# A change to a kernel

A Trainium2 kernel in Tile. Each change is traced through the code before it is run; then its result is given, and at the end why.

## The reference

~~~python
import numpy as np
def setup_inputs():
    B, S, D = 8, 8192, 512
    return {
        "x": np.random.randn(B, S, D).astype(np.float32),
        "lengths": np.random.randint(16, S, size=(B,)).astype(np.int64),
        "w": np.random.randn(D, D).astype(np.float32),
    }
def reference(x, lengths, w):
    B, S, D = x.shape
    pos = np.arange(S)[None, :, None]
    mask = (pos < lengths[:, None, None]).astype(np.float32)
    masked = x * mask
    cs = np.cumsum(masked, axis=1)
    midpoints = (lengths // 2).clip(0)
    b_idx = np.arange(B)
    mid_features = cs[b_idx, midpoints, :]
    return np.matmul(mid_features[:, None, :], w).squeeze(1).astype(np.float32)
import numpy as _np_drawn
_drawn = setup_inputs
def setup_inputs():
    _np_drawn.random.seed(118111574)
    return _drawn()
~~~

## The kernel

This version passes the check below.

~~~python
from contextlib import ExitStack
import concourse.bass as bass
import concourse.tile as tile
from concourse import mybir
from concourse._compat import with_exitstack
F32 = mybir.dt.float32
I32 = mybir.dt.int32
ALU = mybir.AluOpType
AX = mybir.AxisListType
P = 128
@with_exitstack
def kernel_body(
    ctx: ExitStack,
    tc: tile.TileContext,
    x: bass.AP,
    lengths: bass.AP,
    w: bass.AP,
    out: bass.AP,
):
    nc = tc.nc
    ctx.enter_context(nc.allow_non_contiguous_dma(reason="lengths"))
    ctx.enter_context(nc.allow_low_precision(reason="whole numbers below 2**24"))
    B, S, D = x.shape
    U = 8
    KC = D // P
    R = 3
    UB = S // U
    TOP, HEAD = 64, 256
    FRONT = 2
    FB = B // FRONT
    FU, BU = FB * (HEAD - TOP) // P, FB * TOP // P
    HU = HEAD // U
    C = -(-B * (S // 2 // U + 1 - HU) // P)
    C1 = 2
    FAR = 1 << 17
    IDLE = 2
    HALF = 2
    UH = U // HALF
    xu = x.rearrange("b (q u) d -> (b q) (u d)", u=U)
    xh = x.rearrange("b (q u) d -> (b q) (u d)", u=UH)
    lens_words = lengths.tensor.reshape([B]).bitcast(I32).ap().rearrange("(o t) -> o t", o=1)
    ctx.enter_context(tc.tile_critical(no_gpsimd_drain=True))
    def sb(name, shape, dt=F32):
        return ctx.enter_context(nc.sbuf_tensor(name, shape, dt))
    def ps(name, shape):
        return ctx.enter_context(nc.psum_tensor(name, shape, F32))
    def sem(name):
        return tc.alloc_semaphore(name)
    xt = sb("xt", [P, R, U * D])
    xl = sb("xl", [P, HALF, UH * D])
    wt = sb("wt", [P, KC, D])
    lens = sb("lens", [1, 2 * B], I32)
    xb = sb("xb", [P, FRONT, BU * D])
    l16 = sb("l16", [1, B], I32)
    l2 = sb("l2", [1, B], I32)
    mm_ = sb("mm_", [1, B])
    row = sb("row", [1, 2 * (B + 1)])
    row2 = sb("row2", [1, 2 * B])
    up_i = sb("up_i", [1, 1], I32)
    count = sb("count", [1, 1], I32)
    zero = sb("zero", [1, D], mybir.dt.bfloat16)
    ones = sb("ones", [1, P])
    p4 = sb("p4", [P, 1], I32)
    base = sb("base", [P, 1], I32)
    rank = sb("rank", [P, 1])
    q_i = sb("q_i", [P, C], I32)
    v_i = sb("v_i", [P, C * U], I32)
    v_i2 = sb("v_i2", [P, FU + BU, FB], I32)
    h_f = sb("h_f", [P, FB], I32)
    off = sb("off", [P, FB])
    v_h = sb("v_h", [P, FU + BU, FB])
    v8 = sb("v8", [P, C * U])
    z = sb("z", [P, C, B + 2])
    ge = sb("ge", [P, C, B + 1])
    idx = sb("idx", [P, C], I32)
    idx_h = sb("idx_h", [P, 1], I32)
    early = sb("early", [P, C, U, B])
    wc = sb("wc", [P, C, U * B])
    ww = sb("ww", [P, (R * U + FRONT * BU) * B])
    pick_i = sb("pick_i", [P, KC, B], I32)
    pick = sb("pick", [P, KC, B])
    now = sb("now", [P, R], I32)
    wl = sb("wl", [P, U * B])
    fold = sb("fold", [P, B])
    s_sb = sb("s_sb", [P, D])
    c_sb = sb("c_sb", [P, P])
    mf_sb = sb("mf_sb", [P, KC, B])
    o_sb = sb("o_sb", [P, D // 2])
    s_ps = ps("s_ps", [P, D])
    c_ps = ps("c_ps", [P, P])
    mf_ps = ps("mf_ps", [P, KC * B])
    o_ps = ps("o_ps", [P, P])
    bc_ps = ps("bc_ps", [P, D])
    b2_ps = ps("b2_ps", [P, D])
    idle_ps = ps("idle_ps", [P, D])
    s_full = [sem(f"full{k}") for k in range(R)]
    s_front = [sem(f"front{k}") for k in range(FRONT)]
    s_last = [sem(f"last{k}") for k in range(HALF)]
    s_back = [sem(f"back{k}") for k in range(FRONT)]
    s_w = [sem(f"w{k}") for k in range(3)]
    s_len, s_out, s_pool, s_dve, s_pe, s_done, s_wr, s_rdy, s_zero, s_act, s_wl, s_now = (
        sem(n) for n in ("len", "out", "pool", "dve", "pe", "done", "wr", "rdy", "zero", "act", "wl", "now"))
    END = "gather_end"
    HALVES = [slice(0, D // 2), slice(D // 2, D)]
    QUARTERS = [slice(0, D // 2, 2), slice(1, D // 2, 2), slice(2 * P, 3 * P), slice(3 * P, D)]
    W_AT = (0, 2, 3)
    def weights_of(s):
        return ww[:, s * U * B:(s + 1) * U * B]
    def weights_by_rows(at, n):
        return ww[:, at * B:(at + n) * B].rearrange("p (u b) -> p u b", b=B)
    def ring(eng, name, left, body):
        for s in range(R):
            with nc.body(f"{name}_0_{s}", valid_engines=[eng.engine]):
                eng.br_cmp(left, s, f"{name}_1_{s}", f"{name}_end", "IS_GT")
            with nc.body(f"{name}_1_{s}", valid_engines=[eng.engine]):
                body(s)
                if s == R - 1:
                    eng.reg_sub(left, left, R)
                eng.br(f"{name}_0_{(s + 1) % R}")
    def sync(sp):
        left = sp.alloc_register("left_sp")
        full = sp.alloc_register("full_sp")
        have = sp.alloc_register("have_sp")
        sp.reg_mov(full, 16)
        sp.reg_mov(have, 1)
        sp.wait_ge(s_dve, marks["front"])
        sp.load(left, count[:])
        sp.reg_add(left, left, FRONT - 1)
        for f in range(FRONT):
            sp.wait_ge(s_front[f], 16)
            if f == 0:
                sp.wait_ge(s_zero, 1)
            sp.sem_inc(s_rdy, 1)
        sp.br(f"sy_0_{FRONT}")
        def relay(s):
            sp.wait_ge(s_wr, have)
            sp.wait_ge(s_full[s], full)
            sp.sem_inc(s_rdy, 1)
            sp.reg_add(have, have, 1)
            if s == FRONT - 1:
                sp.reg_add(full, full, 16)
        ring(sp, "sy", left, relay)
        with nc.body("sy_end", valid_engines=[sp.engine]):
            sp.wait_ge(s_dve, marks["out"])
            store(sp, 0)
            sp.wait_ge(s_out, 32)
            sp.br(END)
    def scalar(act):
        act.memzero(xt[:, :FRONT, FU * D:]).then_inc(s_zero, 1)
        act.memzero(xl[:]).then_inc(s_zero, 1)
        left = act.alloc_register("left_act")
        turn = act.alloc_register("turn_act")
        act.wait_ge(s_dve, marks["w0"])
        act.copy(out=weights_of(FRONT), in_=wc[:, 0]).then_inc(s_wr, 1)
        act.load(left, count[:])
        act.reg_sub(left, left, 1)
        last = act.snap(left)
        act.mul(out=idx_h[:], in_=idx[:, bass.ds(last, 1)], mul=float(HALF)).then_inc(s_wl, 1)
        act.wait_ge(s_dve, marks["w"])
        act.copy(out=wl[:], in_=wc[:, bass.ds(last, 1)].rearrange("p c e -> p (c e)"),
                 ).then_inc(s_wl, 1)
        act.reg_sub(left, left, 1)
        act.reg_mov(turn, 1)
        act.br("ac_0_0")
        def weigh(s):
            act.wait_ge(s_done, turn)
            c = act.snap(turn)
            act.copy(out=now[:, s:s + 1], in_=idx[:, bass.ds(c, 1)]).then_inc(s_now, 1)
            act.copy(out=weights_of(s), in_=wc[:, bass.ds(c, 1)].rearrange("p c e -> p (c e)"),
                     ).then_inc(s_wr, 1)
            act.reg_add(turn, turn, 1)
        ring(act, "ac", left, weigh)
        with nc.body("ac_end", valid_engines=[act.engine]):
            act.wait_ge(s_pe, 6)
            for j in range(2):
                act.copy(out=o_sb[64:64 + B, j * P:(j + 1) * P],
                         in_=o_ps[64 + 32 * j:64 + 32 * j + B, :P]).then_inc(s_act, 1)
            act.wait_ge(s_act, 2)
            store(act, 1)
            act.br(END)
    def store(eng, g):
        eng.dma_start(out=out[:, HALVES[g]], in_=o_sb[64 * g:64 * g + B]).then_inc(s_out, 16)
    def gpsimd(pool):
        for k in range(4):
            pool.iota(base[32 * k:32 * k + 32], pattern=[[0, 1]],
                      base=64 * (k % 2) + 8 * (k // 2) + 63 * 8 * k,
                      channel_multiplier=16).then_inc(s_pool, 1)
        pool.wait_ge(s_pool, 4)
        pool.iota(v_i2[:, :FU], pattern=[[2, FU], [-(FU // 2), FB]], base=2 * TOP,
                  channel_multiplier=FU // 2)
        pool.iota(v_i2[:, FU:], pattern=[[2, BU], [-(BU // 2), FB]], base=0,
                  channel_multiplier=BU // 2)
        pool.iota(q_i[:], pattern=[[P, C]], base=0, channel_multiplier=0).then_inc(s_pool, 1)
        pool.iota(v_i[:], pattern=[[P * U, C], [1, U]], base=HEAD, channel_multiplier=0)
        pool.iota(pick_i[:], pattern=[[-32, KC], [-1, B]], base=0, channel_multiplier=1,
                  ).then_inc(s_pool, 1)
        def fetch(to, units, at, n, full, skip=0):
            pool.indirect_dma_start(
                out=to, out_offset=None, in_=units,
                in_offset=bass.IndirectOffsetOnAxis(ap=at, axis=0),
                element_offset=skip, bounds_check=n - 1, oob_is_err=False).then_inc(full, 16)
        left = pool.alloc_register("left_pool")
        pool.wait_ge(s_dve, marks["idx"])
        fetch(xt[:, FRONT], xu, idx[:, :1], B * UB, s_full[FRONT])
        pool.wait_ge(s_dve, marks["count"])
        pool.load(left, count[:])
        pool.reg_sub(left, left, 2)
        pool.br("gp_one")
        with nc.body("gp_one", valid_engines=[pool.engine]):
            pool.br_cmp(left, 0, "gp_two", "gp_end", "IS_GT")
        with nc.body("gp_two", valid_engines=[pool.engine]):
            pool.wait_ge(s_done, 1)
            fetch(xt[:, 0], xu, idx[:, 1:2], B * UB, s_full[0])
            pool.sem_inc(s_now, -1)._wait_ge(s_now, 1)
            pool.br("gp_0_1")
        def gather(s):
            pool.sem_inc(s_now, -1)._wait_ge(s_now, 1)
            fetch(xt[:, s], xu, now[:, s:s + 1], B * UB, s_full[s])
        ring(pool, "gp", left, gather)
        with nc.body("gp_end", valid_engines=[pool.engine]):
            pool.wait_ge(s_zero, 2)
            pool.wait_ge(s_wl, 1)
            for h in range(HALF):
                fetch(xl[:, h], xh, idx_h[:], B * S // UH, s_last[h], h * UH * D)
            for f in range(FRONT):
                pool.dma_start(out=xb[:, f], in_=x[FB * f:FB * (f + 1), :TOP].rearrange(
                    "b (q u) d -> q b (u d)", u=BU)).then_inc(s_back[f], 16)
            pool.dma_start(out=wt[:, :2], in_=w[HALVES[0]].rearrange("(p k) d -> p k d", k=2),
                           ).then_inc(s_w[0], 16)
            for k in (2, 3):
                pool.dma_start(out=wt[:, k], in_=w[QUARTERS[k]]).then_inc(s_w[k - 1], 16)
            pool.drain()
            pool.br(END)
    marks = {}
    done = [0]
    def vector(dve):
        def step(do, *args, wait=True, **kw):
            if done[0] and wait:
                dve.wait_ge(s_dve, done[0])
            do(*args, **kw).then_inc(s_dve, 1)
            done[0] += 1
        def fill(t, value):
            step(dve.memset, t, float(value), wait=False)
        def mark(name):
            marks[name] = done[0]
        tt = dve.tensor_tensor
        ts = dve.tensor_scalar
        stt = dve.scalar_tensor_tensor
        fill(ones[:], 1)
        fill(zero[:], 0)
        fill(row[:, :1], 0)
        fill(row[:, B + 1:B + 2], HU)
        fill(row[:, 2 * B + 1:], FAR)
        mark("ones")
        dve.wait_ge(s_len, 16)
        step(ts, out=l16[:], in0=lens[:, ::2], scalar1=4, scalar2=None,
             op0=ALU.logical_shift_right)
        step(ts, out=mm_[:], in0=l16[:], scalar1=float(1 - HU), scalar2=0.0, op0=ALU.add,
             op1=ALU.max)
        step(dve.tensor_tensor_scan, out=row[:, 1:B + 1], data0=ones[:, :B], data1=mm_[:],
             initial=0.0, op0=ALU.mult, op1=ALU.add)
        step(ts, out=row[:, B + 2:2 * B + 1], in0=mm_[:, :B - 1], scalar1=-1.0, scalar2=float(UB),
             op0=ALU.mult, op1=ALU.add)
        mark("row")
        dve.wait_ge(s_pool, 5)
        step(ts, out=p4[:], in0=v_i2[:, FU, :1], scalar1=2, scalar2=None,
             op0=ALU.logical_shift_right)
        step(stt, out=rank[:], in0=p4[:], scalar=-63.0, in1=base[:], op0=ALU.mult, op1=ALU.add)
        step(ts, out=z[:, :, B + 1], in0=q_i[:], scalar1=rank[:], scalar2=None, op0=ALU.add)
        dve.wait_ge(s_pe, 1)
        def over_batches(t, a, n):
            return t.unsqueeze(1).to_broadcast((P, a, n))
        step(tt, out=ge[:], in0=z[:, :, B + 1:].to_broadcast((P, C, B + 1)),
             in1=over_batches(bc_ps[:, :B + 1], C, B + 1), op=ALU.is_ge)
        step(tt, out=z[:, :, :B + 1], in0=ge[:],
             in1=over_batches(bc_ps[:, B + 1:2 * B + 2], C, B + 1), op=ALU.mult)
        step(dve.tensor_reduce, out=idx[:], in_=z[:], axis=AX.X, op=ALU.add)
        mark("idx")
        step(ts, out=l2[:], in0=lens[:, ::2], scalar1=1, scalar2=None, op0=ALU.logical_shift_right)
        step(stt, out=row2[:, :B], in0=l2[:], scalar=1.0, in1=lens[:, ::2], op0=ALU.add,
             op1=ALU.min)
        step(stt, out=row2[:, B:], in0=row[:, :B], scalar=float(U), in1=row2[:, :B],
             op0=ALU.mult, op1=ALU.add)
        mark("row2")
        step(ts, out=up_i[:], in0=row[:, B:B + 1], scalar1=1.0, scalar2=float(P - 1), op0=ALU.max,
             op1=ALU.add)
        step(ts, out=count[:], in0=up_i[:], scalar1=7, scalar2=None, op0=ALU.logical_shift_right)
        mark("count")
        fill(ww[:], 0)
        step(ts, out=h_f[:], in0=v_i2[:, FU], scalar1=FB - 1, scalar2=None, op0=ALU.bitwise_and)
        step(ts, out=off[:], in0=h_f[:], scalar1=0, scalar2=float(FAR), op0=ALU.not_equal,
             op1=ALU.mult)
        step(stt, out=v_h[:], in0=v_i2[:], scalar=0.5, in1=over_batches(off[:], FU + BU, FB),
             op0=ALU.mult, op1=ALU.add)
        dve.wait_ge(s_pe, 2)
        rows, ends = b2_ps[:, :B], b2_ps[:, B:2 * B]
        for at, n, v in ([(f * U, FU, 0) for f in range(FRONT)]
                         + [(R * U + f * BU, BU, FU) for f in range(FRONT)]):
            f = (at // U if v == 0 else (at - R * U) // BU)
            mine = slice(FB * f, FB * (f + 1))
            step(tt, out=weights_by_rows(at, n)[:, :, mine], in0=v_h[:, v:v + n],
                 in1=over_batches(rows[:, mine], n, FB), op=ALU.is_lt, wait=(at == 0))
            if v == 0:
                mark("front")
        dve.wait_ge(s_pool, 6)
        step(stt, out=v8[:], in0=rank[:].to_broadcast((P, C * U)), scalar=float(U), in1=v_i[:],
             op0=ALU.mult, op1=ALU.add)
        def weights(a, e):
            n = e - a
            step(tt, out=early[:, a:e].rearrange("p c u b -> p (c u) b"),
                 in0=v8[:, a * U:e * U].unsqueeze(2).to_broadcast((P, n * U, B)),
                 in1=over_batches(ends, n * U, B), op=ALU.is_lt)
            step(tt, out=wc[:, a:e].rearrange("p c (u b) -> p c u b", b=B), in0=early[:, a:e],
                 in1=ge[:, a:e, :B].unsqueeze(2).to_broadcast((P, n, U, B)), op=ALU.mult)
        weights(0, C1)
        mark("w0")
        weights(C1, C)
        mark("w")
        step(ts, out=pick[:], in0=pick_i[:], scalar1=0, scalar2=None, op0=ALU.is_equal)
        step(dve.tensor_reduce, out=fold[:], in_=pick[:].rearrange("p k b -> p b k"), axis=AX.X,
             op=ALU.add)
        mark("back")
        dve.wait_ge(s_pe, 3)
        for at in HALVES:
            step(dve.tensor_copy, out=s_sb[:, at], in_=s_ps[:, at])
        mark("s")
        dve.wait_ge(s_pe, 4)
        step(dve.tensor_copy, out=c_sb[:], in_=c_ps[:])
        mark("c")
        dve.wait_ge(s_pe, 5)
        step(dve.tensor_copy, out=mf_sb[:].rearrange("p k m -> p (k m)"), in_=mf_ps[:])
        mark("mf")
        dve.wait_ge(s_pe, 6)
        for j in range(2):
            step(dve.tensor_copy, out=o_sb[:B, j * P:(j + 1) * P], in_=o_ps[32 * j:32 * j + B, :P],
                 wait=False)
        mark("out")
        dve.br(END)
    def tensor(pe):
        def add(to, j, weights, rows):
            return pe.matmul(to[32 * j:32 * j + weights.shape[1], :rows.shape[1]], lhsT=weights,
                             rhs=rows, start=False, stop=False, skip_group_check=True,
                             tile_position=(0, 32 * j))
        def clear(to, width):
            pe.matmul(to[:, :width], lhsT=zero[:, :P], rhs=zero[:, :width], start=True, stop=False,
                      skip_group_check=True)
        left = pe.alloc_register("left_pe")
        with nc.body("pe_0", valid_engines=[pe.engine]):
            pe.wait_ge(s_dve, marks["ones"])
            for name, to, of in (("row", bc_ps, row), ("row2", b2_ps, row2)):
                pe.wait_ge(s_dve, marks[name])
                pe.matmul(to[:, :of.shape[1]], lhsT=ones[:], rhs=of[:], start=True, stop=True,
                          ).then_inc(s_pe, 1)
                if name == "row":
                    clear(s_ps, D)
            pe.wait_ge(s_dve, marks["front"])
            pe.load(left, count[:])
            pe.reg_add(left, left, FRONT - 1)
            pe.br("pe_2_0")
        def idle():
            for _ in range(IDLE):
                pe.matmul(idle_ps[:FB], lhsT=v_h[:, 0], rhs=rank[:].to_broadcast((P, D)),
                          start=True, stop=True, skip_group_check=True)
        def slabs(weights, rows, n):
            for u in range(n):
                mm = add(s_ps, u % 4, weights[:, u * B:(u + 1) * B], rows[:, u * D:(u + 1) * D])
            return mm
        def chunk(s):
            pe.sem_inc(s_rdy, -1)._wait_ge(s_rdy, 1)
            slabs(weights_of(s), xt[:, s], U).then_inc(s_done, 1)
        for s in range(R):
            with nc.body(f"pe_0_{s}", valid_engines=[pe.engine]):
                pe.br_cmp(left, s, f"pe_1_{s}", "pe_end", "IS_GT")
            with nc.body(f"pe_1_{s}", valid_engines=[pe.engine]):
                idle()
                pe.br(f"pe_2_{s}")
            with nc.body(f"pe_2_{s}", valid_engines=[pe.engine]):
                chunk(s)
                if s == R - 1:
                    pe.reg_sub(left, left, R)
                pe.br(f"pe_0_{(s + 1) % R}")
        with nc.body("pe_end", valid_engines=[pe.engine]):
            pe.wait_ge(s_dve, marks["back"])
            for to, width in ((o_ps, P), (c_ps, P), (mf_ps, KC * B)):
                clear(to, width)
            pe.wait_ge(s_wl, 2)
            for h in range(HALF):
                pe.wait_ge(s_last[h], 16)
                mm = slabs(wl[:, h * UH * B:(h + 1) * UH * B], xl[:, h], UH)
            mm.then_inc(s_pe, 1)
            def back(f):
                pe.wait_ge(s_back[f], 16)
                for u in range(BU):
                    at = (R * U + f * BU + u) * B
                    for j, cols in enumerate(QUARTERS):
                        mm = add(c_ps, j, ww[:, at:at + B],
                                 xb[:, f, u * D + cols.start:u * D + cols.stop:cols.step])
                if f == FRONT - 1:
                    mm.then_inc(s_pe, 1)
            back(0)
            for k, at in enumerate(QUARTERS):
                if k == 2:
                    back(1)
                if k in (0, 2):
                    pe.wait_ge(s_dve, marks["s"] - 1 + k // 2)
                pe.matmul(mf_ps[:, B * k:B * (k + 1)], lhsT=s_sb[:, at], rhs=fold[:], start=False,
                          stop=False, skip_group_check=True)
            pe.wait_ge(s_dve, marks["c"])
            pe.matmul(mf_ps[:], lhsT=c_sb[:], rhs=pick[:].rearrange(
                "p k m -> p (k m)"), start=False, stop=True, skip_group_check=True,
                ).then_inc(s_pe, 1)
            pe.wait_ge(s_dve, marks["mf"])
            for k in range(KC):
                if k in W_AT:
                    pe.wait_ge(s_w[W_AT.index(k)], 16)
                for j in range(4):
                    mm = add(o_ps, j, mf_sb[:, k], wt[:, k, j * P:(j + 1) * P])
            mm.then_inc(s_pe, 1)
            pe.br(END)
    programs = [(nc.vector, vector, "dv"), (nc.sync, sync, "sy"), (nc.scalar, scalar, "ac"),
                (nc.gpsimd, gpsimd, "gp")]
    for f in range(FRONT):
        nc.sync.dma_start(out=xt[:, f, :FU * D], in_=x[FB * f:FB * (f + 1), TOP:HEAD].rearrange(
            "b (q u) d -> q b (u d)", u=FU)).then_inc(s_front[f], 16)
    nc.scalar.dma_start(out=lens[:], in_=lens_words).then_inc(s_len, 16)
    nc.tensor.br("pe_0")
    for eng, program, name in programs:
        eng.br(f"{name}_0")
    for eng, program, name in programs:
        with nc.body(f"{name}_0", valid_engines=[eng.engine]):
            program(eng)
    tensor(nc.tensor)
    nc.switch_bb(END)
_INS = ['x', 'lengths', 'w']
_OUTS = [((8, 512), 'float32')]
def kernel(**inputs):
    import numpy as _np
    import concourse.bacc as _bacc
    import concourse.tile as _tile
    from concourse import mybir as _mybir
    from concourse.bass_utils import run_bass_kernel_spmd as _run
    nc = _bacc.Bacc("TRN2", target_bir_lowering=False, num_devices=1)
    arrays, args = {}, []
    for name in _INS:
        a = _np.ascontiguousarray(inputs[name])
        if a.dtype.kind in "iu":
            a = a.astype(_np.int64)
        arrays[f"in_{name}_dram"] = a
        args.append(nc.dram_tensor(f"in_{name}_dram", a.shape, _mybir.dt.from_np(a.dtype), kind="ExternalInput").ap())
    for i, (shape, dtype) in enumerate(_OUTS):
        dt = _mybir.dt.from_np(_np.dtype(dtype))
        args.append(nc.dram_tensor(f"out_{i}_dram", shape, dt, kind="ExternalOutput").ap())
    with _tile.TileContext(nc) as tc:
        kernel_body(tc, *args)
    r = _run(nc, [arrays], core_ids=[0])
    got = tuple(r.results[0][f"out_{i}_dram"] for i in range(len(_OUTS)))
    return got[0]
~~~

## The check

Each version is built for the chip and then run in the instruction-level simulator with its race detector on. The run must end, and the outputs must be finite and agree with the reference within bounds. A version can fail by a data race, a semaphore race, a deadlock, NaN or inf, wrong values, a read of memory that it has not written, or a refusal by the build. The simulator fills memory that was never written with NaN and refuses most reads of bytes that still belong to an earlier tile. Tile gives a tile its slot at its first write; tiles of one tag take their slots in the order in which the code first writes them, while other ready work may be reordered; a deadlock over slots is found when the kernel is built. The race detector takes semaphore waits and drains, with what follows from them, as order. Queue order serves between TensorE's matmuls and transposes, except in the row-tile case below; on another engine it does not order a compute instruction's write after an earlier compute instruction's read, whatever the distance. It also counts as data races, when nothing orders them, two engines on one PSUM bank and 32-partition quadrant, reads included; two matmuls from different row tiles of one tiling mode into one bank and quadrant; and two Pool instructions in which different Q7 cores both read or both write the same 16 partitions, the cores being counted from each operand's start partition. A wait on an engine's compute instruction covers its earlier compute instructions. Most reads of SBUF or PSUM bytes last written under another tensor's name are refused, padding included.

## Change 1, to the kernel above

~~~diff
--- before.py
+++ after.py
@@ -21,19 +21,18 @@
     ctx.enter_context(nc.allow_non_contiguous_dma(reason="lengths"))
     ctx.enter_context(nc.allow_low_precision(reason="whole numbers below 2**24"))
     B, S, D = x.shape
-    U = 8
+    U = 16
     KC = D // P
-    R = 3
+    R = 2
     UB = S // U
     TOP, HEAD = 64, 256
-    FRONT = 2
-    FB = B // FRONT
-    FU, BU = FB * (HEAD - TOP) // P, FB * TOP // P
+    FRONT = B * (HEAD - TOP) // P
+    PARTS = 2
+    BU = B * TOP // P // PARTS
     HU = HEAD // U
     C = -(-B * (S // 2 // U + 1 - HU) // P)
-    C1 = 2
     FAR = 1 << 17
-    IDLE = 2
+    IDLE = 4
     HALF = 2
     UH = U // HALF
     xu = x.rearrange("b (q u) d -> (b q) (u d)", u=U)
@@ -47,40 +46,46 @@
     def sem(name):
         return tc.alloc_semaphore(name)
     xt = sb("xt", [P, R, U * D])
-    xl = sb("xl", [P, HALF, UH * D])
+    xl = sb("xl", [P, U * D])
     wt = sb("wt", [P, KC, D])
     lens = sb("lens", [1, 2 * B], I32)
-    xb = sb("xb", [P, FRONT, BU * D])
+    xb = sb("xb", [P, PARTS, BU * D])
+    none = sb("none", [1, B])
     l16 = sb("l16", [1, B], I32)
     l2 = sb("l2", [1, B], I32)
     mm_ = sb("mm_", [1, B])
     row = sb("row", [1, 2 * (B + 1)])
-    row2 = sb("row2", [1, 2 * B])
+    row2 = sb("row2", [1, 2 * B + 1])
     up_i = sb("up_i", [1, 1], I32)
     count = sb("count", [1, 1], I32)
     zero = sb("zero", [1, D], mybir.dt.bfloat16)
     ones = sb("ones", [1, P])
     p4 = sb("p4", [P, 1], I32)
-    base = sb("base", [P, 1], I32)
-    rank = sb("rank", [P, 1])
-    q_i = sb("q_i", [P, C], I32)
+    at_i = sb("at_i", [P, C], I32)
     v_i = sb("v_i", [P, C * U], I32)
-    v_i2 = sb("v_i2", [P, FU + BU, FB], I32)
-    h_f = sb("h_f", [P, FB], I32)
-    off = sb("off", [P, FB])
-    v_h = sb("v_h", [P, FU + BU, FB])
-    v8 = sb("v8", [P, C * U])
+    r_i = sb("r_i", [P, FRONT + PARTS * BU, B], I32)
+    h_f = sb("h_f", [P, B], I32)
+    off = sb("off", [P, B])
+    r_f = sb("r_f", [P, FRONT + PARTS * BU, B])
+    v_f = sb("v_f", [P, C * U])
     z = sb("z", [P, C, B + 2])
     ge = sb("ge", [P, C, B + 1])
     idx = sb("idx", [P, C], I32)
-    idx_h = sb("idx_h", [P, 1], I32)
     early = sb("early", [P, C, U, B])
     wc = sb("wc", [P, C, U * B])
-    ww = sb("ww", [P, (R * U + FRONT * BU) * B])
+    wr = sb("wr", [P, R * U * B])
+    now = sb("now", [P, R], I32)
+    at_l = sb("at_l", [P, HALF])
+    ge_l = sb("ge_l", [P, HALF, B + 1])
+    z_l = sb("z_l", [P, HALF, B + 1])
+    sum_l = sb("sum_l", [P, HALF])
+    idx_l = sb("idx_l", [P, HALF], I32)
+    v_l = sb("v_l", [P, HALF, UH])
+    early_l = sb("early_l", [P, HALF, UH, B])
+    wl = sb("wl", [P, U, B])
+    wb = sb("wb", [P, PARTS * BU, B])
     pick_i = sb("pick_i", [P, KC, B], I32)
     pick = sb("pick", [P, KC, B])
-    now = sb("now", [P, R], I32)
-    wl = sb("wl", [P, U * B])
     fold = sb("fold", [P, B])
     s_sb = sb("s_sb", [P, D])
     c_sb = sb("c_sb", [P, P])
@@ -94,20 +99,17 @@
     b2_ps = ps("b2_ps", [P, D])
     idle_ps = ps("idle_ps", [P, D])
     s_full = [sem(f"full{k}") for k in range(R)]
-    s_front = [sem(f"front{k}") for k in range(FRONT)]
     s_last = [sem(f"last{k}") for k in range(HALF)]
-    s_back = [sem(f"back{k}") for k in range(FRONT)]
+    s_back = [sem(f"back{k}") for k in range(PARTS)]
     s_w = [sem(f"w{k}") for k in range(3)]
-    s_len, s_out, s_pool, s_dve, s_pe, s_done, s_wr, s_rdy, s_zero, s_act, s_wl, s_now = (
-        sem(n) for n in ("len", "out", "pool", "dve", "pe", "done", "wr", "rdy", "zero", "act", "wl", "now"))
+    s_front, s_len, s_out, s_pool, s_dve, s_pe, s_done, s_wr, s_rdy, s_zero, s_act, s_now = (
+        sem(n) for n in ("front", "len", "out", "pool", "dve", "pe", "done", "wr", "rdy", "zero", "act", "now"))
     END = "gather_end"
     HALVES = [slice(0, D // 2), slice(D // 2, D)]
     QUARTERS = [slice(0, D // 2, 2), slice(1, D // 2, 2), slice(2 * P, 3 * P), slice(3 * P, D)]
     W_AT = (0, 2, 3)
     def weights_of(s):
-        return ww[:, s * U * B:(s + 1) * U * B]
-    def weights_by_rows(at, n):
-        return ww[:, at * B:(at + n) * B].rearrange("p (u b) -> p u b", b=B)
+        return wr[:, s * U * B:(s + 1) * U * B]
     def ring(eng, name, left, body):
         for s in range(R):
             with nc.body(f"{name}_0_{s}", valid_engines=[eng.engine]):
@@ -125,53 +127,49 @@
         sp.reg_mov(have, 1)
         sp.wait_ge(s_dve, marks["front"])
         sp.load(left, count[:])
-        sp.reg_add(left, left, FRONT - 1)
-        for f in range(FRONT):
-            sp.wait_ge(s_front[f], 16)
-            if f == 0:
-                sp.wait_ge(s_zero, 1)
-            sp.sem_inc(s_rdy, 1)
-        sp.br(f"sy_0_{FRONT}")
+        sp.reg_sub(left, left, 1)
+        sp.wait_ge(s_zero, 1)
+        sp.wait_ge(s_front, 16)
+        sp.sem_inc(s_rdy, HALF)
+        sp.br("sy_0_0")
         def relay(s):
             sp.wait_ge(s_wr, have)
             sp.wait_ge(s_full[s], full)
             sp.sem_inc(s_rdy, 1)
             sp.reg_add(have, have, 1)
-            if s == FRONT - 1:
+            if s == R - 1:
                 sp.reg_add(full, full, 16)
         ring(sp, "sy", left, relay)
         with nc.body("sy_end", valid_engines=[sp.engine]):
+            sp.wait_ge(s_dve, marks["wl"])
+            for h in range(HALF):
+                sp.wait_ge(s_last[h], 16)
+                sp.sem_inc(s_rdy, 1)
             sp.wait_ge(s_dve, marks["out"])
             store(sp, 0)
-            sp.wait_ge(s_out, 32)
             sp.br(END)
     def scalar(act):
-        act.memzero(xt[:, :FRONT, FU * D:]).then_inc(s_zero, 1)
-        act.memzero(xl[:]).then_inc(s_zero, 1)
+        act.memzero(xl[:, FRONT * D:]).then_inc(s_zero, 1)
         left = act.alloc_register("left_act")
         turn = act.alloc_register("turn_act")
-        act.wait_ge(s_dve, marks["w0"])
-        act.copy(out=weights_of(FRONT), in_=wc[:, 0]).then_inc(s_wr, 1)
+        act.wait_ge(s_dve, marks["w"])
+        for s in range(R):
+            act.copy(out=weights_of(s), in_=wc[:, s]).then_inc(s_wr, 1)
         act.load(left, count[:])
-        act.reg_sub(left, left, 1)
-        last = act.snap(left)
-        act.mul(out=idx_h[:], in_=idx[:, bass.ds(last, 1)], mul=float(HALF)).then_inc(s_wl, 1)
-        act.wait_ge(s_dve, marks["w"])
-        act.copy(out=wl[:], in_=wc[:, bass.ds(last, 1)].rearrange("p c e -> p (c e)"),
-                 ).then_inc(s_wl, 1)
-        act.reg_sub(left, left, 1)
+        act.reg_sub(left, left, 1 + R)
         act.reg_mov(turn, 1)
         act.br("ac_0_0")
         def weigh(s):
             act.wait_ge(s_done, turn)
             c = act.snap(turn)
-            act.copy(out=now[:, s:s + 1], in_=idx[:, bass.ds(c, 1)]).then_inc(s_now, 1)
-            act.copy(out=weights_of(s), in_=wc[:, bass.ds(c, 1)].rearrange("p c e -> p (c e)"),
+            act.copy(out=now[:, s:s + 1], in_=idx[:, bass.ds(c + (R - 1), 1)]).then_inc(s_now, 1)
+            act.copy(out=weights_of(s),
+                     in_=wc[:, bass.ds(c + (R - 1), 1)].rearrange("p c e -> p (c e)"),
                      ).then_inc(s_wr, 1)
             act.reg_add(turn, turn, 1)
         ring(act, "ac", left, weigh)
         with nc.body("ac_end", valid_engines=[act.engine]):
-            act.wait_ge(s_pe, 6)
+            act.wait_ge(s_pe, 7)
             for j in range(2):
                 act.copy(out=o_sb[64:64 + B, j * P:(j + 1) * P],
                          in_=o_ps[64 + 32 * j:64 + 32 * j + B, :P]).then_inc(s_act, 1)
@@ -181,55 +179,60 @@
     def store(eng, g):
         eng.dma_start(out=out[:, HALVES[g]], in_=o_sb[64 * g:64 * g + B]).then_inc(s_out, 16)
     def gpsimd(pool):
+        pool.iota(r_i[:, FRONT:], pattern=[[B * TOP // PARTS, PARTS], [B, BU], [-BU, B]], base=0,
+                  channel_multiplier=BU).then_inc(s_pool, 1)
+        pool.wait_ge(s_pool, 1)
         for k in range(4):
-            pool.iota(base[32 * k:32 * k + 32], pattern=[[0, 1]],
+            pool.iota(at_i[32 * k:32 * k + 32], pattern=[[P, C]],
                       base=64 * (k % 2) + 8 * (k // 2) + 63 * 8 * k,
                       channel_multiplier=16).then_inc(s_pool, 1)
-        pool.wait_ge(s_pool, 4)
-        pool.iota(v_i2[:, :FU], pattern=[[2, FU], [-(FU // 2), FB]], base=2 * TOP,
-                  channel_multiplier=FU // 2)
-        pool.iota(v_i2[:, FU:], pattern=[[2, BU], [-(BU // 2), FB]], base=0,
-                  channel_multiplier=BU // 2)
-        pool.iota(q_i[:], pattern=[[P, C]], base=0, channel_multiplier=0).then_inc(s_pool, 1)
-        pool.iota(v_i[:], pattern=[[P * U, C], [1, U]], base=HEAD, channel_multiplier=0)
+        pool.wait_ge(s_pool, 5)
+        pool.iota(r_i[:, :FRONT], pattern=[[B, FRONT], [-FRONT, B]], base=B * TOP,
+                  channel_multiplier=FRONT)
         pool.iota(pick_i[:], pattern=[[-32, KC], [-1, B]], base=0, channel_multiplier=1,
                   ).then_inc(s_pool, 1)
-        def fetch(to, units, at, n, full, skip=0):
+        def fetch(to, units, at, n, full):
             pool.indirect_dma_start(
                 out=to, out_offset=None, in_=units,
                 in_offset=bass.IndirectOffsetOnAxis(ap=at, axis=0),
-                element_offset=skip, bounds_check=n - 1, oob_is_err=False).then_inc(full, 16)
+                bounds_check=n - 1, oob_is_err=False).then_inc(full, 16)
         left = pool.alloc_register("left_pool")
-        pool.wait_ge(s_dve, marks["idx"])
-        fetch(xt[:, FRONT], xu, idx[:, :1], B * UB, s_full[FRONT])
         pool.wait_ge(s_dve, marks["count"])
         pool.load(left, count[:])
-        pool.reg_sub(left, left, 2)
-        pool.br("gp_one")
-        with nc.body("gp_one", valid_engines=[pool.engine]):
-            pool.br_cmp(left, 0, "gp_two", "gp_end", "IS_GT")
-        with nc.body("gp_two", valid_engines=[pool.engine]):
-            pool.wait_ge(s_done, 1)
-            fetch(xt[:, 0], xu, idx[:, 1:2], B * UB, s_full[0])
-            pool.sem_inc(s_now, -1)._wait_ge(s_now, 1)
-            pool.br("gp_0_1")
+        pool.reg_sub(left, left, 1)
+        pool.wait_ge(s_dve, marks["idx"])
+        pool.br("gp_a_0")
+        for c in range(R):
+            with nc.body(f"gp_a_{c}", valid_engines=[pool.engine]):
+                pool.br_cmp(left, c, f"gp_b_{c}", "gp_rows", "IS_GT")
+            with nc.body(f"gp_b_{c}", valid_engines=[pool.engine]):
+                fetch(xt[:, c], xu, idx[:, c:c + 1], B * UB, s_full[c])
+                pool.br(f"gp_a_{c + 1}" if c + 1 < R else "gp_rows")
+        with nc.body("gp_rows", valid_engines=[pool.engine]):
+            pool.iota(v_i[:], pattern=[[P * U, C], [1, U]], base=HEAD, channel_multiplier=0,
+                      ).then_inc(s_pool, 1)
+            pool.reg_sub(left, left, R)
+            pool.br("gp_0_0")
         def gather(s):
             pool.sem_inc(s_now, -1)._wait_ge(s_now, 1)
             fetch(xt[:, s], xu, now[:, s:s + 1], B * UB, s_full[s])
         ring(pool, "gp", left, gather)
         with nc.body("gp_end", valid_engines=[pool.engine]):
-            pool.wait_ge(s_zero, 2)
-            pool.wait_ge(s_wl, 1)
+            pool.wait_ge(s_pe, 3)
+            pool.wait_ge(s_dve, marks["idx_l"])
             for h in range(HALF):
-                fetch(xl[:, h], xh, idx_h[:], B * S // UH, s_last[h], h * UH * D)
-            for f in range(FRONT):
-                pool.dma_start(out=xb[:, f], in_=x[FB * f:FB * (f + 1), :TOP].rearrange(
+                fetch(xl[:, h * UH * D:(h + 1) * UH * D], xh, idx_l[:, h:h + 1], B * S // UH,
+                      s_last[h])
+            for f in range(PARTS):
+                rows = slice(f * TOP // PARTS, (f + 1) * TOP // PARTS)
+                pool.dma_start(out=xb[:, f], in_=x[:, rows].rearrange(
                     "b (q u) d -> q b (u d)", u=BU)).then_inc(s_back[f], 16)
             pool.dma_start(out=wt[:, :2], in_=w[HALVES[0]].rearrange("(p k) d -> p k d", k=2),
                            ).then_inc(s_w[0], 16)
             for k in (2, 3):
                 pool.dma_start(out=wt[:, k], in_=w[QUARTERS[k]]).then_inc(s_w[k - 1], 16)
             pool.drain()
+            pool.wait_ge(s_out, 32)
             pool.br(END)
     marks = {}
     done = [0]
@@ -248,89 +251,102 @@
         stt = dve.scalar_tensor_tensor
         fill(ones[:], 1)
         fill(zero[:], 0)
+        fill(none[:], 0)
         fill(row[:, :1], 0)
         fill(row[:, B + 1:B + 2], HU)
         fill(row[:, 2 * B + 1:], FAR)
         mark("ones")
+        dve.wait_ge(s_pool, 1)
+        step(ts, out=p4[:], in0=r_i[:, FRONT, :1], scalar1=3, scalar2=None,
+             op0=ALU.logical_shift_right)
+        dve.wait_ge(s_pool, 5)
+        step(stt, out=z[:, :, B + 1], in0=p4[:].to_broadcast((P, C)), scalar=-63.0, in1=at_i[:],
+             op0=ALU.mult, op1=ALU.add)
         dve.wait_ge(s_len, 16)
-        step(ts, out=l16[:], in0=lens[:, ::2], scalar1=4, scalar2=None,
+        step(ts, out=l16[:], in0=lens[:, ::2], scalar1=5, scalar2=None,
              op0=ALU.logical_shift_right)
-        step(ts, out=mm_[:], in0=l16[:], scalar1=float(1 - HU), scalar2=0.0, op0=ALU.add,
+        step(stt, out=mm_[:], in0=l16[:], scalar=float(1 - HU), in1=none[:], op0=ALU.add,
              op1=ALU.max)
         step(dve.tensor_tensor_scan, out=row[:, 1:B + 1], data0=ones[:, :B], data1=mm_[:],
              initial=0.0, op0=ALU.mult, op1=ALU.add)
         step(ts, out=row[:, B + 2:2 * B + 1], in0=mm_[:, :B - 1], scalar1=-1.0, scalar2=float(UB),
              op0=ALU.mult, op1=ALU.add)
         mark("row")
-        dve.wait_ge(s_pool, 5)
-        step(ts, out=p4[:], in0=v_i2[:, FU, :1], scalar1=2, scalar2=None,
-             op0=ALU.logical_shift_right)
-        step(stt, out=rank[:], in0=p4[:], scalar=-63.0, in1=base[:], op0=ALU.mult, op1=ALU.add)
-        step(ts, out=z[:, :, B + 1], in0=q_i[:], scalar1=rank[:], scalar2=None, op0=ALU.add)
-        dve.wait_ge(s_pe, 1)
-        def over_batches(t, a, n):
-            return t.unsqueeze(1).to_broadcast((P, a, n))
-        step(tt, out=ge[:], in0=z[:, :, B + 1:].to_broadcast((P, C, B + 1)),
-             in1=over_batches(bc_ps[:, :B + 1], C, B + 1), op=ALU.is_ge)
-        step(tt, out=z[:, :, :B + 1], in0=ge[:],
-             in1=over_batches(bc_ps[:, B + 1:2 * B + 2], C, B + 1), op=ALU.mult)
-        step(dve.tensor_reduce, out=idx[:], in_=z[:], axis=AX.X, op=ALU.add)
-        mark("idx")
-        step(ts, out=l2[:], in0=lens[:, ::2], scalar1=1, scalar2=None, op0=ALU.logical_shift_right)
-        step(stt, out=row2[:, :B], in0=l2[:], scalar=1.0, in1=lens[:, ::2], op0=ALU.add,
-             op1=ALU.min)
-        step(stt, out=row2[:, B:], in0=row[:, :B], scalar=float(U), in1=row2[:, :B],
-             op0=ALU.mult, op1=ALU.add)
-        mark("row2")
         step(ts, out=up_i[:], in0=row[:, B:B + 1], scalar1=1.0, scalar2=float(P - 1), op0=ALU.max,
              op1=ALU.add)
         step(ts, out=count[:], in0=up_i[:], scalar1=7, scalar2=None, op0=ALU.logical_shift_right)
         mark("count")
-        fill(ww[:], 0)
-        step(ts, out=h_f[:], in0=v_i2[:, FU], scalar1=FB - 1, scalar2=None, op0=ALU.bitwise_and)
+        step(ts, out=l2[:], in0=lens[:, ::2], scalar1=1, scalar2=None, op0=ALU.logical_shift_right)
+        step(stt, out=row2[:, :B], in0=l2[:], scalar=1.0, in1=lens[:, ::2], op0=ALU.add,
+             op1=ALU.min)
+        dve.wait_ge(s_pe, 1)
+        def over(t, a, n):
+            return t.unsqueeze(1).to_broadcast((P, a, n))
+        starts, jumps = bc_ps[:, :B + 1], bc_ps[:, B + 1:2 * B + 2]
+        step(tt, out=ge[:], in0=z[:, :, B + 1:].to_broadcast((P, C, B + 1)),
+             in1=over(starts, C, B + 1), op=ALU.is_ge)
+        step(tt, out=z[:, :, :B + 1], in0=ge[:], in1=over(jumps, C, B + 1), op=ALU.mult)
+        step(dve.tensor_reduce, out=idx[:], in_=z[:], axis=AX.X, op=ALU.add)
+        mark("idx")
+        step(stt, out=row2[:, B:2 * B], in0=row[:, :B], scalar=float(U), in1=row2[:, :B],
+             op0=ALU.mult, op1=ALU.add)
+        step(ts, out=row2[:, 2 * B:], in0=count[:], scalar1=float(HALF * P),
+             scalar2=float(-HALF * P), op0=ALU.mult, op1=ALU.add)
+        mark("row2")
+        fill(wl[:, FRONT:], 0)
+        dve.wait_ge(s_pool, 6)
+        step(ts, out=h_f[:], in0=r_i[:, FRONT], scalar1=BU * B - 1, scalar2=None,
+             op0=ALU.bitwise_and)
         step(ts, out=off[:], in0=h_f[:], scalar1=0, scalar2=float(FAR), op0=ALU.not_equal,
              op1=ALU.mult)
-        step(stt, out=v_h[:], in0=v_i2[:], scalar=0.5, in1=over_batches(off[:], FU + BU, FB),
+        step(stt, out=r_f[:], in0=r_i[:], scalar=1.0 / B, in1=over(off[:], FRONT + PARTS * BU, B),
              op0=ALU.mult, op1=ALU.add)
         dve.wait_ge(s_pe, 2)
-        rows, ends = b2_ps[:, :B], b2_ps[:, B:2 * B]
-        for at, n, v in ([(f * U, FU, 0) for f in range(FRONT)]
-                         + [(R * U + f * BU, BU, FU) for f in range(FRONT)]):
-            f = (at // U if v == 0 else (at - R * U) // BU)
-            mine = slice(FB * f, FB * (f + 1))
-            step(tt, out=weights_by_rows(at, n)[:, :, mine], in0=v_h[:, v:v + n],
-                 in1=over_batches(rows[:, mine], n, FB), op=ALU.is_lt, wait=(at == 0))
-            if v == 0:
-                mark("front")
-        dve.wait_ge(s_pool, 6)
-        step(stt, out=v8[:], in0=rank[:].to_broadcast((P, C * U)), scalar=float(U), in1=v_i[:],
-             op0=ALU.mult, op1=ALU.add)
-        def weights(a, e):
-            n = e - a
-            step(tt, out=early[:, a:e].rearrange("p c u b -> p (c u) b"),
-                 in0=v8[:, a * U:e * U].unsqueeze(2).to_broadcast((P, n * U, B)),
-                 in1=over_batches(ends, n * U, B), op=ALU.is_lt)
-            step(tt, out=wc[:, a:e].rearrange("p c (u b) -> p c u b", b=B), in0=early[:, a:e],
-                 in1=ge[:, a:e, :B].unsqueeze(2).to_broadcast((P, n, U, B)), op=ALU.mult)
-        weights(0, C1)
-        mark("w0")
-        weights(C1, C)
+        rows, ends, base = b2_ps[:, :B], b2_ps[:, B:2 * B], b2_ps[:, 2 * B:2 * B + 1]
+        step(tt, out=wl[:, :FRONT], in0=r_f[:, :FRONT], in1=over(rows, FRONT, B), op=ALU.is_lt)
+        step(tt, out=wb[:], in0=r_f[:, FRONT:], in1=over(rows, PARTS * BU, B), op=ALU.is_lt,
+             wait=False)
+        mark("front")
+        dve.wait_ge(s_pool, 7)
+        step(stt, out=v_f[:], in0=z[:, 0, B + 1:].to_broadcast((P, C * U)), scalar=float(U),
+             in1=v_i[:], op0=ALU.mult, op1=ALU.add)
+        step(tt, out=early[:].rearrange("p c u b -> p (c u) b"),
+             in0=v_f[:].unsqueeze(2).to_broadcast((P, C * U, B)), in1=over(ends, C * U, B),
+             op=ALU.is_lt)
+        step(tt, out=wc[:].rearrange("p c (u b) -> p c u b", b=B), in0=early[:],
+             in1=ge[:, :, :B].unsqueeze(2).to_broadcast((P, C, U, B)), op=ALU.mult)
         mark("w")
+        step(tt, out=at_l[:], in0=z[:, :HALF, B + 1], in1=base.to_broadcast((P, HALF)), op=ALU.add)
+        step(stt, out=ge_l[:], in0=at_l[:].unsqueeze(2).to_broadcast((P, HALF, B + 1)),
+             scalar=1.0 / HALF, in1=over(starts, HALF, B + 1), op0=ALU.mult, op1=ALU.is_ge)
+        step(tt, out=z_l[:], in0=ge_l[:], in1=over(jumps, HALF, B + 1), op=ALU.mult)
+        step(dve.tensor_reduce, out=sum_l[:], in_=z_l[:], axis=AX.X, op=ALU.add)
+        step(stt, out=idx_l[:], in0=sum_l[:], scalar=float(HALF), in1=at_l[:], op0=ALU.mult,
+             op1=ALU.add)
+        mark("idx_l")
+        step(stt, out=v_l[:], in0=at_l[:].unsqueeze(2).to_broadcast((P, HALF, UH)),
+             scalar=float(UH), in1=over(v_i[:, :UH], HALF, UH), op0=ALU.mult, op1=ALU.add)
+        step(tt, out=early_l[:].rearrange("p h u b -> p (h u) b"),
+             in0=v_l[:].rearrange("p h u -> p (h u)").unsqueeze(2).to_broadcast((P, U, B)),
+             in1=over(ends, U, B), op=ALU.is_lt)
         step(ts, out=pick[:], in0=pick_i[:], scalar1=0, scalar2=None, op0=ALU.is_equal)
         step(dve.tensor_reduce, out=fold[:], in_=pick[:].rearrange("p k b -> p b k"), axis=AX.X,
              op=ALU.add)
-        mark("back")
         dve.wait_ge(s_pe, 3)
+        step(tt, out=wl[:].rearrange("p (h u) b -> p h u b", h=HALF), in0=early_l[:],
+             in1=ge_l[:, :, :B].unsqueeze(2).to_broadcast((P, HALF, UH, B)), op=ALU.mult)
+        mark("wl")
+        dve.wait_ge(s_pe, 4)
         for at in HALVES:
             step(dve.tensor_copy, out=s_sb[:, at], in_=s_ps[:, at])
         mark("s")
-        dve.wait_ge(s_pe, 4)
+        dve.wait_ge(s_pe, 5)
         step(dve.tensor_copy, out=c_sb[:], in_=c_ps[:])
         mark("c")
-        dve.wait_ge(s_pe, 5)
+        dve.wait_ge(s_pe, 6)
         step(dve.tensor_copy, out=mf_sb[:].rearrange("p k m -> p (k m)"), in_=mf_ps[:])
         mark("mf")
-        dve.wait_ge(s_pe, 6)
+        dve.wait_ge(s_pe, 7)
         for j in range(2):
             step(dve.tensor_copy, out=o_sb[:B, j * P:(j + 1) * P], in_=o_ps[32 * j:32 * j + B, :P],
                  wait=False)
@@ -344,7 +360,6 @@
         def clear(to, width):
             pe.matmul(to[:, :width], lhsT=zero[:, :P], rhs=zero[:, :width], start=True, stop=False,
                       skip_group_check=True)
-        left = pe.alloc_register("left_pe")
         with nc.body("pe_0", valid_engines=[pe.engine]):
             pe.wait_ge(s_dve, marks["ones"])
             for name, to, of in (("row", bc_ps, row), ("row2", b2_ps, row2)):
@@ -352,50 +367,49 @@
                 pe.matmul(to[:, :of.shape[1]], lhsT=ones[:], rhs=of[:], start=True, stop=True,
                           ).then_inc(s_pe, 1)
                 if name == "row":
-                    clear(s_ps, D)
-            pe.wait_ge(s_dve, marks["front"])
+                    for at, width in ((s_ps, D), (o_ps, P), (c_ps, P), (mf_ps, KC * B)):
+                        clear(at, width)
             pe.load(left, count[:])
-            pe.reg_add(left, left, FRONT - 1)
-            pe.br("pe_2_0")
+            pe.reg_sub(left, left, 1)
+            pe.br("pe_end")
         def idle():
             for _ in range(IDLE):
-                pe.matmul(idle_ps[:FB], lhsT=v_h[:, 0], rhs=rank[:].to_broadcast((P, D)),
+                pe.matmul(idle_ps[:B], lhsT=r_f[:, 0], rhs=ge[:, 0, :1].to_broadcast((P, D)),
                           start=True, stop=True, skip_group_check=True)
         def slabs(weights, rows, n):
             for u in range(n):
                 mm = add(s_ps, u % 4, weights[:, u * B:(u + 1) * B], rows[:, u * D:(u + 1) * D])
             return mm
-        def chunk(s):
-            pe.sem_inc(s_rdy, -1)._wait_ge(s_rdy, 1)
-            slabs(weights_of(s), xt[:, s], U).then_inc(s_done, 1)
+        def taken():
+            return pe.sem_inc(s_rdy, -1)._wait_ge(s_rdy, 1)
+        with nc.body("pe_end", valid_engines=[pe.engine]):
+            for h in range(HALF):
+                taken()
+                mm = slabs(wl[:, h * UH:(h + 1) * UH].rearrange("p u b -> p (u b)"),
+                           xl[:, h * UH * D:(h + 1) * UH * D], UH)
+            mm.then_inc(s_pe, 1)
+            pe.br_cmp(turn, 0, "pe_tail", "pe_first", "IS_GT")
+        with nc.body("pe_first", valid_engines=[pe.engine]):
+            pe.reg_mov(turn, 1)
+            pe.br("pe_0_0")
         for s in range(R):
             with nc.body(f"pe_0_{s}", valid_engines=[pe.engine]):
+                idle()
                 pe.br_cmp(left, s, f"pe_1_{s}", "pe_end", "IS_GT")
             with nc.body(f"pe_1_{s}", valid_engines=[pe.engine]):
-                idle()
-                pe.br(f"pe_2_{s}")
-            with nc.body(f"pe_2_{s}", valid_engines=[pe.engine]):
-                chunk(s)
+                taken()
+                slabs(weights_of(s), xt[:, s], U).then_inc(s_done, 1)
                 if s == R - 1:
                     pe.reg_sub(left, left, R)
                 pe.br(f"pe_0_{(s + 1) % R}")
-        with nc.body("pe_end", valid_engines=[pe.engine]):
-            pe.wait_ge(s_dve, marks["back"])
-            for to, width in ((o_ps, P), (c_ps, P), (mf_ps, KC * B)):
-                clear(to, width)
-            pe.wait_ge(s_wl, 2)
-            for h in range(HALF):
-                pe.wait_ge(s_last[h], 16)
-                mm = slabs(wl[:, h * UH * B:(h + 1) * UH * B], xl[:, h], UH)
-            mm.then_inc(s_pe, 1)
+        with nc.body("pe_tail", valid_engines=[pe.engine]):
             def back(f):
                 pe.wait_ge(s_back[f], 16)
                 for u in range(BU):
-                    at = (R * U + f * BU + u) * B
                     for j, cols in enumerate(QUARTERS):
-                        mm = add(c_ps, j, ww[:, at:at + B],
+                        mm = add(c_ps, j, wb[:, f * BU + u],
                                  xb[:, f, u * D + cols.start:u * D + cols.stop:cols.step])
-                if f == FRONT - 1:
+                if f == PARTS - 1:
                     mm.then_inc(s_pe, 1)
             back(0)
             for k, at in enumerate(QUARTERS):
@@ -416,14 +430,16 @@
                 for j in range(4):
                     mm = add(o_ps, j, mf_sb[:, k], wt[:, k, j * P:(j + 1) * P])
             mm.then_inc(s_pe, 1)
-            pe.br(END)
+            pe.br_cmp(begin, 0, "pe_0", END, "IS_GT")
     programs = [(nc.vector, vector, "dv"), (nc.sync, sync, "sy"), (nc.scalar, scalar, "ac"),
                 (nc.gpsimd, gpsimd, "gp")]
-    for f in range(FRONT):
-        nc.sync.dma_start(out=xt[:, f, :FU * D], in_=x[FB * f:FB * (f + 1), TOP:HEAD].rearrange(
-            "b (q u) d -> q b (u d)", u=FU)).then_inc(s_front[f], 16)
+    nc.sync.dma_start(out=xl[:, :FRONT * D], in_=x[:, TOP:HEAD].rearrange(
+        "b (q u) d -> q b (u d)", u=FRONT)).then_inc(s_front, 16)
     nc.scalar.dma_start(out=lens[:], in_=lens_words).then_inc(s_len, 16)
-    nc.tensor.br("pe_0")
+    begin, left, turn = (nc.tensor.alloc_register(f"{n}_pe") for n in ("begin", "left", "turn"))
+    for reg in (begin, left, turn):
+        nc.tensor.reg_mov(reg, 0)
+    nc.tensor.br_cmp(begin, 0, "pe_end", "pe_0", "IS_GT")
     for eng, program, name in programs:
         eng.br(f"{name}_0")
     for eng, program, name in programs:
~~~

### Trace

1. Hunks in order.
- Constants: U 16, R 2, UB 512, FRONT 12, PARTS 2, BU 2, HU 16, C = ceil(8*241/128) = 16, UH 8.
- Buffers: `xl` becomes flat and also holds the front rows. `wl`, `wb` and `wr` replace `ww`. `at_i`, `r_i`, `r_f`, `none` and the `_l` tensors are new.
- Semaphores: one `s_front`; `s_wl` goes.
- sync: `s_rdy` rises by 2 for the front, and later once per half of the last chunk.
- scalar: two initial weight copies, then turns use column turn+1.
- gpsimd: new iotas, guarded initial gathers, late `v_i`, and the wait on `s_out`.
- vector: new index and weight arithmetic.
- tensor: `pe_end` runs twice, selected by `turn`; the clears move early; `s_pe` now reaches 7.

2. Space. Per partition, `xt` is 65536 bytes, `xl` 32768, and `wt`, `xb`, `early` and `wc` 8192 each. The rest is small, so the total is near 150 KiB against about 208 usable. This closes.

3. Does the PE control flow end? `begin` is 0, so `br_cmp(begin, 0, "pe_end", "pe_0", "IS_GT")` goes to `pe_0`. That sets left = count-1 and branches to `pe_end`. Two `taken()` calls follow, turn is 0, and `pe_first` sets it to 1. The ring runs count-1 chunks, then `pe_end` runs again and goes to `pe_tail`. `s_pe` values: row 1, row2 2, front 3, last chunk 4, c 5, mf 6, o 7. The waits on 3, 4, 5, 6 and 7 in vector, scalar and gpsimd name these same events. `left`, `turn` and `begin` are bound before `tensor(nc.tensor)` is called.

4. Tokens on `s_rdy`. Sync gives 2, then count-1, then 2. PE takes 2, count-1, 2. Only sync raises it and only PE lowers it, so counts agree in order.

5. Front data. `xl[:, :FRONT*D]` is loaded with partition 8q+b and row 64+12q+u. `r_i[:, :FRONT]` = 512+8u-12b'+12(8q+b) = 8*(64+12q+u)+12(b-b'). Scaled by 1/8 this is the row when b = b'. For the back rows the value is 8*(32f+2q+u)+2(b-b'), matching x rows 32f+2q+u. The `h_f` mask of 15 gives 2(b-b') mod 16, zero only for b = b', so `off` excludes other batches. Slabs 12 to 15 have `wl` filled with 0 and `xl` zeroed by `memzero`; sync waits on `front`, `s_zero` and `s_front` before giving the tokens. No unwritten byte is read.

6. Rank. `p4` = r_i[:, 12, 0]>>3 = 2p>>3 = p//4. With p = 32k+4a+e, -63*p4 + at_i gives a + 16e + 64(k%2) + 8(k//2) + 128c, a permutation of 0..127 plus the chunk base. `z[:, :, B+1]` is not overwritten later, since the product writes only `:B+1`.

7. Pool iotas. `at_i` slices start at partitions 32k, so Q7 assignment differs from that of full-height iotas. The Trainium skill's GPSIMD page says consecutive Pool instructions are no barrier between cores. `pool.wait_ge(s_pool, 1)` precedes the slices and `pool.wait_ge(s_pool, 5)` follows them; among the slices, partitions are disjoint. `s_pool` 6 covers `r_i[:, :FRONT]` and `pick_i`, and 7 is `v_i`. The read of `r_i[:, FRONT]` at 1 touches other bytes than the write still under way. Closed.

8. Units. mm_ = max((l>>5)+1-16, 0), the number of 16-row units past row 256 up to the midpoint. `none` is filled before `mm_` reads it. `ends` = 16*start+rows and v_f = 16*rank+256+2048c+u, so the comparison selects rows below l//2+1. `ge` excludes later batches.

9. Last chunk. base = (count-1)*256, and at_l = rank+128h+base counts half units. at_l/2 >= start is the right test for integer starts. idx_l = 2*sum+at_l indexes `xh` in 8-row units. v_l = 8*at_l+256+u agrees with the 8-row span. Half h of `wl` meets half h of `xl`. Out-of-range entries include 2*FAR and are skipped; the bytes left are finite front data or zeros, with weight 0. The chunks in `xt` are 0 to count-2, all full, so no skipped row leaves NaN there.

10. Reuse of `xl` and `wl`. Pool does `pool.wait_ge(s_pe, 3)` and waits for `idx_l` before the fetch. Vector waits on `s_pe` 3 before rewriting `wl`. PE's second visit takes tokens that sync gives after `wl` and `s_last[h]`. Both directions are ordered.

11. Ring by hand, count = 8. Pool fetches idx 0 and 1 into slots 0 and 1. Scalar copies weights 0 and 1, then left = 8-1-2 = 5. Turn 1 waits for `s_done` 1 and puts idx 2 in `now[:, 0]`; turn 5, the last, puts idx 6 in slot 0. Pool does 5 further gathers, left = 7-2. Sync relays 7 with `s_full` thresholds 16, 16, 32, 32 and so on. `now[:, 0]` is rewritten at turn 3 after `s_done` 3, which follows chunk 2's gather. Weight slots follow the same rule. For count = 1 the lefts are -2 or 0 and every ring exits.

12. Could there be a waiting cycle through late `v_i`? Before `gp_rows` Pool waits for `s_pool` 1 and 5, `count` and `idx`; none needs `v_i`. Front needs `s_pool` 6, already given. `w` needs 7; scalar then gives `s_wr`. Pool's `s_pe` 3 needs only the front. No cycle.

13. PSUM. While vector reads `bc_ps`, PE clears `s_ps`, `o_ps`, `c_ps` and `mf_ps`. Do they share a bank? `bc_ps` and `s_ps` are each a full 2 KiB wide, and the earlier `idle_ps` matmul writes 512 columns, which the Trainium skill's PSUM page limits to one bank. With c, mf and o ahead of them, the wide tensors must therefore be bank-aligned. Later reads of `s_ps`, `c_ps` and `mf_ps` follow their own `s_pe` counts, with no later PE write there. Each vector instruction has one PSUM input at most: `at_l`, `ge_l`, `z_l`, `early_l` pair it with SBUF.

14. Removed waits. `marks["back"]` guarded `pick` and `fold`; PE now waits for `marks["s"] - 1`, later than both. `wb` is inside `front`, which the first token carries. `idle()` reads `r_f` and `ge`, also before `front`. `wb`'s `wait=False` follows the `wl` step's wait on the same queue. `s_out` 32 has moved to Pool.

15. Weighing. No step left a fault. The riskiest access is the second use of `xl`, closed by `pool.wait_ge(s_pe, 3)` and the tokens after `s_last[h]`. Remaining doubt lies in builder acceptance of the three-level iota over `r_i[:, FRONT:]` and the re-entered block. The forecast is a pass.

Verdict before the run: it passes the check (chance of passing: 86 in 100).

### Result

The version passed the check.

## Why change 1 passed

A near version failed with a data race:

~~~text
RaceCondition: Serialization hazard (Pool instruction with Q7 core 2 writing SBUF partitions 32-47 then Pool instruction with Q7 core 0 writing SBUF partitions 32-47): the earlier instruction is Pool instruction #6 and engine Pool is only synchronized with Pool instructions through #4 when the current instruction issues; two Q7 cores both reading, or both writing, the same 16 SBUF partitions at the same time can corrupt data and hang the Pool engine (seen on trn2 hardware). Make the Pool engine wait for the earlier instruction's completion before it issues the current one.
Earlier instruction:
[cut]
~~~

From that version to this one:

~~~diff
--- before.py
+++ after.py
@@ -182,8 +182,10 @@
         pool.iota(r_i[:, FRONT:], pattern=[[B * TOP // PARTS, PARTS], [B, BU], [-BU, B]], base=0,
                   channel_multiplier=BU).then_inc(s_pool, 1)
+        pool.wait_ge(s_pool, 1)
         for k in range(4):
             pool.iota(at_i[32 * k:32 * k + 32], pattern=[[P, C]],
                       base=64 * (k % 2) + 8 * (k // 2) + 63 * 8 * k,
                       channel_multiplier=16).then_inc(s_pool, 1)
+        pool.wait_ge(s_pool, 5)
         pool.iota(r_i[:, :FRONT], pattern=[[B, FRONT], [-FRONT, B]], base=B * TOP,
                   channel_multiplier=FRONT)
~~~

The place most easily broken is the run of Pool iotas. Q7 cores are counted from the start partition of the operand, so the iota on `at_i[32 * k:32 * k + 32]` with k = 1 is written by cores 0 and 1 on partitions 32-63, while a full-height iota on `r_i` has core 2 on partitions 32-47. Two cores would then write the same 16 partitions.

Two lines keep this right. `pool.wait_ge(s_pool, 1)` makes Pool wait for the full-height iota on `r_i[:, FRONT:]` before the four slices. `pool.wait_ge(s_pool, 5)` makes it wait for all four slices before the iota on `r_i[:, :FRONT]`; each of the five raises `s_pool` by 1.

The near version lacks both waits. Its message names core 2, then core 0, on partitions 32-47, with Pool synchronized only through #4 when the earlier instruction is #6. That order fits the full-height iota followed by the k = 1 slice, the pair the first wait separates; likely, since the instructions themselves are cut. The second wait covers the opposite order; its removal alone is not run.

The rule comes from the message. The kernel before the change had `pool.wait_ge(s_pool, 4)` between its `base` slices, which came first, and the full-height iotas.

On a chip. No chip run of this version is shown, and a pass in the simulator leaves that open.

The trace in hindsight. The forecast was right. Step 7 decided it: it names both waits and closes the hazard with them, though it argues from the skill's missing barrier between cores rather than from two cores meeting on one 16-partition block. Step 13 is false in one detail: "c, mf and o ahead of them" holds for `bc_ps` and `idle_ps`, but `s_ps` is allocated first; the bank alignment it reaches is an inference. Step 14 holds: `marks["s"] - 1` does follow `pick` and `fold`. The pass settles step 15's doubts over the iota and the re-entered block.

To carry over. When a change reorders Pool instructions whose operands start at different partitions, count the Q7 cores from each operand's start partition and check for a completion wait or an explicit drain wherever two different cores both read or both write the same 16 partitions, in either order.
